# A change to a kernel

A Trainium2 kernel in raw Bass. Each change is traced through the code before it is run; then its result is given, and at the end why.

## The inputs

From the reference program:

~~~python
D_MODEL = 1024
BATCH = 1
SEQ = 256
DEPTH = 2
N_A_LAYERS = DEPTH // 2
N_B_LAYERS = DEPTH - N_A_LAYERS
PLE_DIM = 256
SSM_DIM = D_MODEL
SSM_GROUP_DIM = 16
SSM_GROUPS = SSM_DIM // SSM_GROUP_DIM
SSM_STATE = 64
SSM_CHUNK = 128
N_HEADS = 8
HEAD_DIM = 64
Q_BLOCK = 128
REL_BUCKETS = 32
REL_MAX_EXACT = REL_BUCKETS // 2
REL_MAX_DIST = 128
D_FF = 2816
CONV_WIDTH = 3
NEG_INF = -1e30
EPS = 1e-6
A_HEADS = 8
A_KV_HEADS = 2
A_WIDTH = A_HEADS * HEAD_DIM
A_KV_WIDTH = A_KV_HEADS * HEAD_DIM
IDX_HEADS = 4
IDX_DIM = 64
IDX_SCALE = (IDX_HEADS * IDX_DIM) ** -0.5
TOPK_MAX = 256
POOL_WINDOWS = (2, 4, 8, 16)
POOL_GROUP = 128
POOL_WIDTH = POOL_GROUP * len(POOL_WINDOWS)
EVEN_MIX_WIDTH = A_WIDTH + POOL_WIDTH
EVEN_IN_COLS = A_WIDTH + 2 * A_KV_WIDTH + IDX_HEADS * IDX_DIM + IDX_DIM + IDX_HEADS + POOL_WIDTH
C_HEADS = 16
C_WIDTH = C_HEADS * HEAD_DIM
D_FF_2 = -(-8 * D_MODEL // (3 * 256)) * 256
N_EVEN = (DEPTH + 1) // 2
N_ODD = DEPTH // 2
def setup_inputs(seed=0):
    out = dict(first_inputs(seed))
    for name, value in second_inputs(seed + 1).items():
        if name != "x":
            out[name + "_2"] = value
    return out
def setup_inputs(seed=0):
    import zlib
    import numpy as np
    out = dict(_drawn_inputs(seed))
    spreads = {}
    factors = {'ssm_norm': 3.835,
     'ssm_lambda_re': 8.0,
     'lambda_q1': 3.418,
     'lambda_k1': 4.62,
     'lambda_q2': 2.94,
     'lambda_k2': 4.326,
     'ple_norm': 3.691,
     'ev_q_norm_g_2': 8.0,
     'ev_k_norm_g_2': 8.0}
    for name, (base, spread) in spreads.items():
        noise = np.random.default_rng([zlib.crc32(name.encode()), seed]).standard_normal(out[name].shape)
        drawn = base * np.exp(spread * noise) if base else spread * noise
        out[name] = __import__('jax').numpy.asarray(drawn.astype(out[name].dtype))
    for name, factor in factors.items():
        out[name] = (out[name] * factor).astype(out[name].dtype)
    return out
~~~

## The kernel

This version passes the check below. Parts that the changes do not touch are left out, as marked.

~~~python
import math
from contextlib import ExitStack
import numpy as np
import concourse.bass as bass
from concourse import mybir
P = 128
D = 1024
T = 256
KT = D // P
TT = T // P
FF = 2816
STEPS = FF // (2 * P)
GROUPS, GDIM, STATE = 64, 16, 64
PAIRS = GROUPS // 2
HEADS, HD = 8, 64
SEL = 64
# ... lines 17 to 20 left out
ROUND = 1.5 * 2.0 ** 23
# ... lines 22 to 47 left out
MIX = 15264
class Count:
    def __init__(self, sem):
        self.sem, self.n, self.i, self.per = sem, 0, None, 0
# ... lines 52 to 58 left out
class Counts:
# ... lines 60 to 65 left out
    def up(self, ins, name):
        c = self.of(name)
        c.n += 1
        ins.then_inc(c.sem, 1)
    def up_and_wait(self, ins, name):
        self.up(ins, name)
        self.eng.wait_ge(self.of(name).sem, self.of(name).value())
    def tell(self, name):
        c = self.of(name)
        c.n += 1
        self.eng.sem_inc(c.sem, 1)
    def wait(self, name, k=1):
        c = self.of(name)
        c.n += k
        self.eng.wait_ge(c.sem, c.value())
# ... lines 81 to 87 left out
def program(nc, a, out):
# ... lines 89 to 91 left out
    with ctx:
        def sb(name, shape, dt=f32):
            return ctx.enter_context(nc.sbuf_tensor(name, shape, dt))
# ... lines 95 to 98 left out
        sq = sb("sq", [P, KT, T])
        par = sb("par", [P, N_COLS])
# ... lines 101 to 106 stand in the diff
        with nc.sbuf_tensor("s5_area", [P, 2, 2 * KT, T], f32) as s5_area:
            pass
        opnd = [sb(f"opnd{i}", [P, 2, KT, T], f32r) for i in range(2)] + [opnd_first]
        acc = ctx.enter_context(nc.psum_tensor("acc", [P, 4, 512], f32))
        up = [ctx.enter_context(nc.psum_tensor(f"up{i}", [P, 2, T], f32)) for i in range(2)]
        aux = [ctx.enter_context(nc.psum_tensor(f"aux{i}", [P, 512], f32)) for i in range(2)]
        eps, neg_lam, sub_g, lam_e = little[:, 0:1], little[:, 1:2], little[:, 2:3], little[:, 3:5]
        def pcol(name, lo=0, n=None):
# ... lines 115 to 120 left out
        def sem(name):
            if name not in sems:
                sems[name] = ctx.enter_context(nc.semaphore(name))
            return sems[name]
# ... lines 125 to 127 left out
        dma = {n: sem(f"dma_{n}") for n in DMAS}
        def carve(*sizes):
            at, views = 0, []
# ... lines 131 to 141 left out
        (s_cs, s_sn, s_p, s_c, s_b, s_y, s_tmat, s_prep, s_mag, s_phi, s_e, s_t, s_init) = carve(
            (PAIRS, P), (PAIRS, P), (2, 2, 2 * T), (2, PAIRS, 32), (2, KT, P), (2, T), (P,), (3, PAIRS), (PAIRS,),
            (PAIRS,), (3, PAIRS), (2, 2, 2), (2, 2))
        s_p = s_p.rearrange("p a e (k t) -> p a e k t", k=2)
        s_work = s_y.rearrange("p a (b c) -> p (a b) c", c=PAIRS)
        s_m = s5_area[:, 0].rearrange("p k t -> p (k t)").rearrange(
            "p (m e k t) -> p m e k t", m=4, e=2, k=2)
        s_raw = s5_area[:, 1].rearrange("p k t -> p (k t)").rearrange(
            "p (a b c) -> p a b c", a=4, b=PAIRS)
        (f_u, f_c, f_gg, f_h, f_pe) = carve((4, 258), (4, T), (2, T), (2, T), (4, T))
# ... lines 152 to 163 stand in the diff
        b_hi, b_lo = (v[:, START["w_in"] + 2].rearrange("p (r m c) -> p r m c", r=2, m=KT) for v in (w_hi, w_lo))
        def by_chunk(v):
            return v.rearrange("p e k (c t) -> p e (k c) t", c=2)
        def chunks(v):
            return v.rearrange("p e (c t) -> p e c t", c=2)
        def local(table, n, k):
            return table[:, 2 * n:2 * n + 2].unsqueeze(2).broadcast_to([P, 2, k, P])
        def hi(name):
            return opnd[SET[name]][:, 0]
        def lo(name):
            return opnd[SET[name]][:, 1]
        block = ctx.enter_context(nc.Block())
        @block.sync
        def _(sp):
# ... lines 178 to 197 left out
        def _(pool):
            c = Counts(pool, sem)
            def low_part(s, k=0):
                c.wait("w_hi_ready")
# ... lines 202 to 207 stand in the diff
                low_part(s)
            def sums(n):
                m, r = s_m[:, n % 3], s_m[:, 3]
# ... lines 211 to 213 left out
            def products(n):
                z = s_m[:, n % 3]
                c.wait("s5_scan")
                if n:
# ... lines 218 to 223 stand in the diff
                if n == KT:
# ... lines 225 to 239 left out
            c.wait("pool_in", 2)
            src, dst = e_u, e_pb
            for g in range(4):
                wdt = 2 ** g
                c.up_and_wait(nc.gpsimd.tensor_tensor(dst[:, g:, 16:], src[:, g:, 16:], src[:, g:, 16 - wdt:16 + T - wdt],
                                                      ALU.add), "pool_step")
                src, dst = dst, e_pa if g % 2 == 0 else e_pb
            pool.wait_ge(dma["causal"], 48)
# ... lines 248 to 250 left out
            pool.wait_ge(sem("pool_step"), c.of("pool_step").value())
# ... lines 252 to 254 left out
        def _(act):
# ... lines 256 to 258 left out
            def high_part(s, i=None):
                dyn = 0 if i is None else i
                act.wait_ge(ring_full[s % RING], dyn * 16 + 16 * (s // RING + 1))
                if s >= SPLIT:
                    act.wait_ge(sem("mm_done"), dyn * RING + (s - SPLIT + 1))
                c.up(A(w_hi[:, s % SPLIT], ring[:, s % RING], ACT.Copy), "w_hi_ready")
            def high_parts_to(s):
                while ahead[0] <= min(s, N_SLOTS - 1):
                    high_part(ahead[0])
                    ahead[0] += 1
# ... lines 269 to 273 left out
            def from_psum(name, m, src, buf, scale=1.0):
# ... lines 275 to 277 left out
                c.up_and_wait(A(b, src, ACT.Copy, scale=scale), "act_step")
                c.up(A(hi(name)[:, m], b, ACT.Copy), "hi_ready")
            def rms(tokens=False):
                nc.scalar.preload_act_table_set("natural_log_exp_and_others")
                c.wait("ssq")
                c.up_and_wait(A(rstd[:], aux[1][:, 0:T], ACT.Ln, scale=1.0 / D, bias=eps), "act_step")
                c.up(A(rstd[:], rstd[:], ACT.Exp, scale=-0.5), "rstd")
                if tokens:
                    c.up_and_wait(A(tok[:, 2:4], aux[0][:, 0:2], ACT.Ln, scale=1.0 / D, bias=eps), "act_step")
                    c.up(A(tok[:, 2:4], tok[:, 2:4], ACT.Exp, scale=-0.5), "rstd_tok")
            act.dma_start(s_prep, a["s5_par"]).then_inc(dma["s5_par"], 16)
            act.dma_start(s_tmat, a["tmat"]).then_inc(dma["s5_t"], 16)
# ... lines 290 to 302 left out
            act.dma_start(s_b, a["s5_b"]).then_inc(dma["s5_mat"], 16)
# ... lines 304 to 306 left out
            c.wait("s5_turn")
            c.up(A(w[:, 4], s_phi, ACT.Sin, scale=TWO_PI), "s5_sc")
            c.up(A(w[:, 5], s_phi, ACT.Sin, scale=TWO_PI / 2), "s5_sc")
            c.up(A(s_e[:, 2], w[:, 12], ACT.Sin, scale=TWO_PI), "s5_sc")
# ... lines 311 to 317 stand in the diff
            s5_tables(0)
            c.wait("eps")
            rms()
# ... lines 321 to 324 left out
            act.wait_ge(sem("mm_done"), 3)
            c.up(A(b_hi, s_b, ACT.Copy), "b_hi")
            c.wait("s5_c_ready")
            for m in range(KT):
                act.wait_ge(sem("up_free"), m // 2 + 1)
# ... lines 330 to 336 stand in the diff
                c.up_and_wait(A(s_y[:, 1], s_y[:, 0], ACT.Gelu_apprx_tanh), "act_step")
                c.up(A(hi("s5")[:, m], s_y[:, 1], ACT.Copy), "hi_ready")
# ... lines 339 to 342 left out
            for m in range(KT):
                s = START["glu"] + m
                high_parts_to(s + 2)
                act.wait_ge(sem("mm_done"), s + 1)
# ... lines 347 to 396 left out
            def residual(name, S):
# ... lines 398 to 413 stand in the diff
                c.wait("neg_max")
# ... lines 415 to 419 left out
            def attn_copy(n, at, per):
                nk = n % 2 + 1
                c.wait("at_ps")
                src = up[n % 2][:].rearrange("p a t -> p (a t)").rearrange("p (j k q) -> p j k q", j=per, k=4 // per)
# ... lines 424 to 435 left out
            act.dma_start(d_half, a["halves"]).then_inc(dma["halves"], 16)
# ... lines 437 to 449 stand in the diff
                    attn_copy(n - 3, d_at, 1)
                if n % 2 and 5 <= n < 2 * HEADS + 5:
                    h = (n - 5) // 2
# ... lines 453 to 466 stand in the diff
            ffn(1, "ple1")
            ple(1, ["even"])
# ... lines 469 to 471 left out
            act.dma_start(e_causal, a["causal"]).then_inc(dma["causal"], 16)
            act.dma_start(e_cnt, a["count"]).then_inc(dma["causal"], 16)
# ... lines 474 to 482 stand in the diff
                    softmax_exp(n, e_l, e_st)
# ... lines 484 to 504 left out
            for n in range(STICKS + 5):
                if n < STICKS:
                    c.wait("z_sb")
                    t = k_t[:, n % 2]
                    c.up_and_wait(A(t, k_z[:, n % 4], ACT.Abs), "act_step")
                    c.up_and_wait(A(t, t, ACT.Exp, scale=-1.0), "act_step")
# ... lines 511 to 524 left out
        def _(dve):
            c = Counts(dve, sem)
            V = nc.vector
            def step(ins):
                c.up_and_wait(ins, "dve_step")
            def low_tile(name, m, squares=True):
                c.wait("hi_ready")
# ... lines 532 to 535 left out
            def low_of(name, m, buf):
                c.wait("hi_ready")
                c.up(V.tensor_tensor(lo(name)[:, m], buf[:, m % 2], hi(name)[:, m].bitcast(f32), ALU.subtract),
                     "lo_ready")
            def add_square(m):
                c.wait("sq_ready")
                if m > 1:
                    dve.wait_ge(sem("sq_sum"), c.of("sq_sum").value())
                if m:
                    c.up(V.tensor_tensor(sq[:, 0], sq[:, 0], sq[:, m], ALU.add), "sq_sum")
            def over_rms(dst, u):
                c.up_and_wait(V.tensor_tensor(dst, up[u][:], rstd[:].unsqueeze(1).broadcast_to([P, 2, T]), ALU.mult),
                              "up_free")
# ... lines 549 to 556 left out
            c.up_and_wait(V.tensor_tensor(w[:, 1], lr, w[:, 0], ALU.mult), "s5_mu")
# ... lines 558 to 566 left out
            def s5_turns(g):
                q = slice(8 * g, 8 * g + 8)
                step(V.tensor_tensor(s_cs[:, q], s_tmat.unsqueeze(1).broadcast_to([P, 8, P]),
                                     s_phi[:, q].unsqueeze(2).broadcast_to([P, 8, P]), ALU.mult))
                less_whole_turns(s_sn[:, q], s_cs[:, q], s_sn[:, q])
                c.tell("s5_frac")
            def s5_cosines(g):
                q = slice(8 * g, 8 * g + 8)
# ... lines 575 to 580 stand in the diff
            for m in range(KT):
# ... lines 582 to 598 stand in the diff
                    step(V.tensor_scalar(w[:, 6], w[:, 6], -2.0, 1.0, ALU.mult, ALU.add))
                    step(V.tensor_tensor(w[:, 6], w[:, 6], s_mag, ALU.mult))
                    step(V.tensor_scalar(w[:, 6], w[:, 6], -1.0, None, ALU.add))
# ... lines 602 to 612 left out
                    step(V.tensor_tensor(w[:, 10], w[:, 10], w[:, 11], ALU.subtract))
                    step(V.tensor_tensor(w[:, 10], w[:, 10], w[:, 8], ALU.mult))
# ... lines 615 to 620 stand in the diff
                    fi = w[:, 10].unsqueeze(2).broadcast_to([P, PAIRS, 32])
                    step(V.tensor_tensor(t0, cr, fr, ALU.mult))
                    step(V.tensor_tensor(t1, ci, fi, ALU.mult))
                    step(V.tensor_tensor(s_c[:, 0], t0, t1, ALU.subtract))
                    step(V.tensor_tensor(t0, cr, fi, ALU.mult))
                    step(V.tensor_tensor(t1, ci, fr, ALU.mult))
# ... lines 627 to 645 stand in the diff
            def s5_scans(n):
                z = s_m[:, n % 3]
# ... lines 648 to 665 left out
            def s5_back(n):
                if n:
                    c.wait("s5_y")
                for e in range(2):
# ... lines 670 to 677 stand in the diff
                                                     ALU.mult, ALU.add), "s5_ysum")
            def s5_low(m):
                c.wait("hi_ready")
                c.up(V.tensor_tensor(lo("s5")[:, m], s_y[:, 1], hi("s5")[:, m].bitcast(f32), ALU.subtract), "lo_ready")
# ... lines 682 to 696 left out
            for m in range(KT):
# ... lines 698 to 700 left out
                c.up_and_wait(V.tensor_tensor(x[:, m], x[:, m], f_h[:, 0], ALU.add), "x_ready")
# ... lines 702 to 704 left out
            def ffn(l, end):
# ... lines 706 to 710 left out
                c.wait("rstd")
                def tile(s, k, u, i, n, parity, part):
                    dve.wait_ge(sem("mm_done"), s + k + 1 if i is None else i * 6 + (s + k + 1))
                    us = f_u[:, 0:2, 2:258]
                    if conv:
                        over_rms(us, u)
                        for t in range(2):
# ... lines 718 to 726 left out
                            ins = V.scalar_tensor_tensor(f_c[:, t], f_u[:, t, 0:256], w4[0], f_c[:, t], ALU.mult, ALU.add)
                            if t == 0:
                                c.up_and_wait(ins, "g_ready")
# ... lines 730 to 740 left out
                    c.up_and_wait(V.tensor_tensor(hl, f_h[:, 0], hh.bitcast(f32), ALU.subtract), "h_ready")
# ... lines 742 to 753 left out
                for m in range(KT):
                    if m % 2 == 0:
                        c.wait("acc_bank") if m < KT - 2 else dve.wait_ge(sem("mm_done"), S + 33)
                    c.up_and_wait(V.tensor_tensor(x[:, m], x[:, m], acc[:, m // 2, (m % 2) * T:(m % 2) * T + T],
# ... lines 758 to 767 left out
            def ple(l, ends):
                S = START[f"ple{l}"]
                u0 = BANK[f"ple{l}"]
                c.wait("rstd")
                for g in range(4):
                    b = 2 * (g % 2)
                    dve.wait_ge(sem("mm_done"), S + (0 if g == 0 else g + 1) + 1)
                    over_rms(f_u[:, b:b + 2, 2:258], (u0 + g) % 2)
                    c.tell("ple_u")
                    if g == 0:
                        dve.wait_ge(sem("mm_done"), S + 2)
# ... lines 779 to 781 left out
                    for e in range(2):
                        m = 2 * g + e
                        c.up_and_wait(V.tensor_tensor(x[:, m], x[:, m], f_c[:, b + e], ALU.add), "x_ready")
# ... lines 785 to 791 left out
            def residual(name, S, u0):
                for g in range(4):
                    dve.wait_ge(sem("mm_done"), S + g + 1)
                    for e in range(2):
                        m = 2 * g + e
                        c.up_and_wait(V.tensor_tensor(x[:, m], x[:, m], up[(u0 + g) % 2][:, e], ALU.add), "x_ready")
                        if m:
                            low_tile(name, m - 1)
                    c.tell("up_free")
                low_tile(name, KT - 1)
            def values(s, u, dst, n):
# ... lines 803 to 816 stand in the diff
                L = lbuf[:, b].rearrange("p (c k) -> p c k", c=2)[:, :, 0:nk]
                c.wait("scores")
                S2 = acc[:, 2 * b:2 * b + 2, 0:nk]
                c.up_and_wait(V.scalar_tensor_tensor(L, S2, HD ** -0.5, bias.unsqueeze(1).broadcast_to([P, 2, nk]),
# ... lines 821 to 844 left out
            S, u0 = START["kvq"], BANK["kvq"]
# ... lines 846 to 848 left out
            for g in range(4):
                values(S + g, (u0 + g) % 2, d_v[:, :, g * 256:(g + 1) * 256], 256)
                c.tell("up_free")
            c.wait("rstd")
            def diff_normed(n):
                dst = (d_k if n % 2 == 0 else d_q)[:, 2 * (n // 2):2 * (n // 2) + 2]
                c.up_and_wait(V.scalar_tensor_tensor(dst, d_tmp[:, n % 3].rearrange("p (a t) -> p a t", a=2),
                                                     pcol("qk", n % 2, 1),
# ... lines 857 to 878 stand in the diff
                                                ALU.mult, ALU.subtract), "lo_ready")
# ... lines 880 to 884 left out
            S, u0 = START["evin"], BANK["evin"]
            c.wait("rstd_tok")
            dve.wait_ge(sem("mm_done"), S + 1)
            for t in range(TT):
                step(V.tensor_scalar(e_v[:, t], up[u0 % 2][:, t, 0:P], tok[:, 2 + t:3 + t], None, ALU.mult))
                step(V.tensor_scalar(e_w[:, t], up[u0 % 2][:, t, P:P + 4], tok[:, 2 + t:3 + t], 1.0 / 16,
                                     ALU.mult, ALU.mult))
# ... lines 892 to 915 stand in the diff
                step(V.tensor_copy(sc, e_causal[:, qb, 0:nk]))
                for h in range(4):
                    rel = acc[:, h, 0:nk]
# ... lines 919 to 932 stand in the diff
                if 1 <= n <= 8:
# ... lines 934 to 941 left out
            S, u0 = START["qkv"], BANK["qkv"]
# ... lines 943 to 946 left out
            c.wait("rstd")
            for n in range(8):
                dve.wait_ge(sem("mm_done"), S + 5 + n)
# ... lines 950 to 978 left out
        def _(pe):
            c = Counts(pe, sem)
            MM = nc.tensor.matmul
# ... lines 982 to 994 left out
            def up_slot(name, s, i=None, fresh=False, tiles=2):
                slot_ready(s, i)
                o = bank(i)
                b = s % SPLIT
                for k in range(KT):
                    if fresh:
                        c.wait("hi_ready")
                        c.wait("lo_ready")
                    for m in range(tiles):
                        w = slice((2 * k + m) * P, (2 * k + m + 1) * P)
                        ins = three(o[:, m], w_hi[:, b, w], w_lo[:, b, w], hi(name)[:, k], lo(name)[:, k],
                                    k == 0 and m == 0, k == KT - 1)
                c.up(ins, "mm_done")
            def token_slot(name, s, fresh=False):
# ... lines 1009 to 1011 left out
                for k in range(KT):
                    if fresh:
                        c.wait("hi_ready")
# ... lines 1015 to 1021 left out
            def down_slot(s, ops, first, last, i=None, each=False):
                slot_ready(s, i)
                b = s % SPLIT
                for m in range(KT):
                    for k in range(2):
                        w = slice((8 * k + m) * P, (8 * k + m + 1) * P)
                        ins = three(acc[:, m // 2, (m % 2) * T:(m % 2) * T + T], w_hi[:, b, w], w_lo[:, b, w],
                                    opnd[1][:, 0, ops + k], opnd[1][:, 1, ops + k],
                                    first and k == 0 and m % 2 == 0, last and k == 1)
# ... lines 1031 to 1038 stand in the diff
                        ins = MM(aux[0][:, t:t + 1], sq[:, 0, t * P:(t + 1) * P], ones[:, 0:1], start=True, stop=True)
                c.up(ins, "ssq")
            pe.wait_ge(dma["par"], 16)
            c.wait("lam_prod")
            c.up(MM(aux[1][:, 0:2], ones, tok[:, 0:2], start=True, stop=True), "lam_sum")
# ... lines 1044 to 1050 stand in the diff
            c.wait("b_lo")
            def s5_in(n):
                m, b = n // 2, n % 2
                if n % 4 == 0:
                    c.wait("u_lo")
# ... lines 1056 to 1063 left out
            def s5_out(n):
                m, b = n // 2, n % 2
                c.wait("s5_out_pool")
                if n % 2 == 0 and m >= 2:
                    c.wait("s5_ysum")
                for part, order in ((0, (0, 1)), (1, (1, 0))):
                    for e in range(2):
                        q = 2 * b + e
                        for k in range(2):
                            ins = MM(aux[m % 2][32 * q:32 * q + 32, 0:T], s_c[:, order[k], 2 * n + e],
                                     s_p[:, part, e, k], start=(part == 0 and k == 0), stop=(part == 1 and k == 1),
# ... lines 1075 to 1089 stand in the diff
            for m in range(KT):
                up_slot("s5", S + m, fresh=(m == 0))
# ... lines 1092 to 1116 left out
            def ple(l):
# ... lines 1118 to 1120 left out
                rms()
                c.wait("pe_ready", 2)
                ins = down_slot(S + 1, 6, True, True)
# ... lines 1124 to 1134 stand in the diff
                if n >= 2:
                    c.wait("at_sb", per)
# ... lines 1137 to 1153 left out
            rms(True)
            token_slot("kv", S + 1)
            token_slot("kv", S + 2)
# ... lines 1157 to 1168 stand in the diff
                h, qb = n // 2, n % 2
                if n >= 2:
# ... lines 1171 to 1176 left out
            def diff_values(h):
                pe.wait_ge(sem("at_sb"), 2 * h + 2)
                if h >= 2:
# ... lines 1180 to 1196 stand in the diff
            assert used[0] == BANK["wo"]
            for g in range(4):
# ... lines 1199 to 1201 left out
            S = START["evin"]
# ... lines 1203 to 1226 stand in the diff
            def even_scores(n):
                h, qb = n // 2, n % 2
# ... lines 1229 to 1236 left out
            for n in range(8 + 4):
# ... lines 1238 to 1241 left out
                if n >= 5 and n % 2:
                    h = (n - 5) // 2
                    pe.wait_ge(sem("at_sb"), at0 + 4 * (h + 1))
                    if h >= 2:
                        pe.wait_ge(sem("hi_ready"), KT * UNIT["mixed"] + h - 1)
                    for e in range(2):
                        o = aux[h % 2][HD * e:HD * e + HD]
                        at = e_at[:, 2 * (h % 2) + e]
# ... lines 1250 to 1276 left out
            for n in range(STICKS + 4):
# ... lines 1278 to 1293 left out
                if n >= 4:
# ... lines 1295 to 1297 left out
                    if h % 2 == 0 and m >= 2:
                        pe.wait_ge(sem("hi_ready"), KT * UNIT["stick"] + m - 1)
# ... lines 1300 to 1310 left out
def _up(*cols):
    w = np.concatenate(cols, axis=1)
    if w.shape[1] < 256:
        w = np.pad(w, ((0, 0), (0, 256 - w.shape[1])))
    return w.reshape(KT, P, 256).transpose(1, 0, 2).reshape(P, 2048)
# ... lines 1316 to 1326 left out
def _stream(i):
# ... lines 1328 to 1341 left out
    s += [_up(c) for c in _pieces(i["attn_w_o"][0])] + ffn(1) + ple(1)
    w = i["ev_w_in_2"][0]
# ... lines 1344 to 1350 stand in the diff
    s += _ffn_slots(i["ffn_w1_2"][0], i["ffn_w3_2"][0], i["ffn_w2_2"][0])
# ... lines 1352 to 1427 left out
~~~

## The check

Each version is built for the chip and then run in the instruction-level simulator with its race detector on. The run must end, and the outputs must be finite and agree with the reference within bounds. A version can fail by a data race, a semaphore race, a deadlock, NaN or inf, wrong values, a read of memory that it has not written, or a refusal by the build. The simulator fills memory that was never written with NaN and refuses most reads of bytes that still belong to an earlier tile.

## Change 1, to the kernel above

~~~diff
--- before.py
+++ after.py
@@ -101,6 +101,8 @@
         rstd = sb("rstd", [P, T])
         tok = sb("tok", [P, 4])
         little = sb("little", [P, 8])
+        with nc.sbuf_tensor("mix_r", [P, MIX], f32r) as mix_r:
+            pass
         mix = sb("mix", [P, MIX])
         with nc.sbuf_tensor("opnd_first", [P, 2, KT, T], f32r) as opnd_first:
             pass
@@ -152,12 +154,20 @@
         (d_k, d_q, d_v, d_bias, d_tmp, d_sq, d_l, d_a, d_at, d_st, d_half) = carve(
             (KT, T), (KT, T), (TT, D), (HEADS, T), (3, 2 * T), (2, 2 * T), (2, 2 * T), (2, T),
             (2, 2 * T), (64,), (P,))
+        at = KT * T * 2 + TT * D + HEADS * T + 5 * 2 * T
+        d_sq_r = mix_r[:, at:at + 4 * T].rearrange("p (a b) -> p a b", a=2)
+        at += 2 * 2 * T + 2 * T + 2 * 2 * T + 64 + P
+        d_half_r = mix_r[:, at:at + P]
         d_oh = mix[0:33, 0:384 + HEADS]
         (e_v, e_k, e_q, e_pl, e_tmp, e_sq, e_l, e_a, e_at, e_mask, e_causal, e_w, e_rel, e_st, e_m8,
          e_out, e_cnt, e_pw, e_half, e_u, e_pa) = carve(
             (TT, P), (T,), (4, T), (3, T), (3, 2 * T), (2, 2 * T), (2, 2 * T), (2, 2 * T), (4, 2 * T),
             (2, T), (2, T), (TT, 4), (T,), (64,), (8,), (2, T), (4, T), (4, P), (P,),
             (4, 16 + T), (4, 16 + T))
+        at = 256 + 256 + 4 * T + 3 * T + 5 * 2 * T
+        e_sq_r = mix_r[:, at:at + 4 * T].rearrange("p (a b) -> p a b", a=2)
+        at += 2 * 2 * T
+        e_half_r = mix_r[:, at:at + P]
         e_pb = e_tmp.rearrange("p a b -> p (a b)")[:, 0:4 * (16 + T)].rearrange("p (a b) -> p a b", a=4)
         (k_k, k_q, k_v, k_mask, k_tri, k_z, k_t, k_b, k_a, k_out) = carve(
             (KT, T), (KT, T), (TT, D), (384,), (P,), (4, 384), (2, 384), (2, 384), (2, 384), (2, T))
@@ -202,6 +212,16 @@
                 r, b = (s + k) % RING, (s + k) % SPLIT
                 c.up(nc.gpsimd.tensor_tensor(w_lo[:, b], ring[:, r], w_hi[:, b].bitcast(f32), ALU.subtract),
                      "w_ready")
+            c.wait("s5_turn")
+            pool.wait_ge(dma["s5_t"], 16)
+            for g in range(2, 4):
+                q = slice(8 * g, 8 * g + 8)
+                c.up_and_wait(nc.gpsimd.tensor_tensor(s_cs[:, q], s_tmat.unsqueeze(1).broadcast_to([P, 8, P]),
+                                                      s_phi[:, q].unsqueeze(2).broadcast_to([P, 8, P]), ALU.mult),
+                              "pool_step")
+                c.up_and_wait(nc.gpsimd.tensor_scalar(s_sn[:, q], s_cs[:, q], ROUND, -ROUND, ALU.add, ALU.add),
+                              "pool_step")
+                c.up(nc.gpsimd.tensor_tensor(s_sn[:, q], s_cs[:, q], s_sn[:, q], ALU.subtract), "s5_frac_pool")
             c.wait("w_hi_ready")
             c.wait("w_ready")
             for s in range(1, START["glu"]):
@@ -218,6 +238,11 @@
                     c.wait("s5_y_cos")
                 c.up(nc.gpsimd.tensor_tensor(by_chunk(s_p[:, 0]), local(s_cs, n, 4), by_chunk(z), ALU.mult),
                      "s5_out_pool")
+                if n:
+                    c.wait("s5_y")
+                c.up(nc.gpsimd.tensor_tensor(chunks(s_p[:, 1, :, 1]), local(s_sn, n, 2), chunks(z[:, :, 1]), ALU.mult),
+                     "s5_out_pool")
+            c.wait("s5_tables", 4)
             for n in range(2 * KT + 1):
                 if n < 2 * KT:
                     sums(n)
@@ -311,7 +336,7 @@
             c.up(A(w[:, 13], w[:, 12], ACT.Sin, scale=TWO_PI / 2), "s5_sc")
             def s5_tables(g):
                 q = slice(8 * g, 8 * g + 8)
-                c.wait("s5_frac")
+                c.wait("s5_frac" if g < 2 else "s5_frac_pool")
                 c.up_and_wait(A(s_cs[:, q], s_sn[:, q], ACT.Sin, scale=TWO_PI / 2), "s5_sin")
                 c.up(A(s_sn[:, q], s_sn[:, q], ACT.Sin, scale=TWO_PI), "s5_sin")
                 c.up(A(s_cs[:, q], s_cs[:, q], ACT.Square), "s5_half")
@@ -330,7 +355,7 @@
                 c.up(A(hi("s5")[:, m], sq[:, m], ACT.Copy), "u_hi")
             high_parts_to(START["glu"])
             for m in range(KT):
-                if m == KT - 1:
+                if m == KT - 2:
                     act.wait_ge(sem("s5_bu"), 2 * KT)
                     high_parts_to(START["glu"] + SPLIT - 1)
                 c.wait("s5_ysum")
@@ -398,16 +423,21 @@
                 for m in range(KT):
                     high_parts_to(S + m // 2 + 2)
                     operand_tile(name, m)
-            def head_norms(n, count, raw, sqb, first):
+            def head_norms(n, count, raw, sqb, sq_r, first, banks):
                 if n < count:
                     if n >= 2:
                         act.wait_ge(sem("qk_ready"), first + n - 1)
                     c.wait("hn_raw")
-                    c.up(A(sqb[:, n % 2], raw[:, n % 3], ACT.Square), "hn_sq")
+                    c.up_and_wait(A(sqb[:, n % 2], raw[:, n % 3], ACT.Square), "act_step")
+                    if n:
+                        act.wait_ge(sem("hn_ssq"), first + n)
+                    c.up(A(sq_r[:, 0], sqb[:, n % 2], ACT.Copy), "hn_sq")
                 if 1 <= n <= count:
                     b = sqb[:, (n - 1) % 2]
                     c.wait("hn_ssq")
-                    c.up_and_wait(A(b, acc[:, (n - 1) % 2], ACT.Ln, scale=1.0 / HD, bias=eps), "hn_ln")
+                    dve_read = sem("hn_lo")
+                    act.wait_ge(dve_read, first + n)
+                    c.up_and_wait(A(b, banks[(n - 1) % 2], ACT.Ln, scale=1.0 / HD, bias=eps), "hn_ln")
                     c.up(A(b, b, ACT.Exp, scale=-0.5), "hn_rstd")
             def softmax_exp(n, lbuf, st):
                 nk = P * (n % 2 + 1)
@@ -437,13 +467,15 @@
             c.wait("bias_sb")
             act.dma_start(a["scratch"], d_sq[0:HEADS, 0, 0:384].unsqueeze(1).broadcast_to([HEADS, P, 384])).then_inc(dma["bias_w"], 16)
             rms(True)
+            act.wait_ge(dma["halves"], 16)
+            c.up(A(d_half_r, d_half, ACT.Copy), "half_r")
             act.wait_ge(dma["bias_w"], 16)
             act.dma_start(d_bias, a["scratch_toeplitz"]).then_inc(dma["bias_r"], 16)
             for n in range(8 + 1):
                 high_parts_to(S + 4 + n + 2)
-                head_norms(n, 8, d_tmp, d_sq, 0)
+                head_norms(n, 8, d_tmp, d_sq, d_sq_r, 0, [acc[:, 0], acc[:, 1]])
             high_parts_to(S + 14)
-            for n in range(2 * HEADS + 7):
+            for n in range(2 * HEADS + 9):
                 if n < 2 * HEADS:
                     softmax_exp(n, d_l, d_st)
                 if 3 <= n < 2 * HEADS + 3:
@@ -453,14 +485,14 @@
                     c.wait("pv")
                     c.up(A(sq[:, h], aux[h % 2][:, 0:T], ACT.Copy), "o_raw")
                     c.up(A(d_q[:, h], aux[h % 2][:, 0:T], ACT.Square), "o_sq")
-                if n % 2 and n >= 7:
-                    h = (n - 7) // 2
+                if n % 2 == 0 and 8 <= n < 2 * HEADS + 8:
+                    h = n // 2 - 4
                     c.wait("o_ssq")
                     c.up_and_wait(A(d_q[:, h], aux[h % 2][:, T:2 * T], ACT.Ln, scale=1.0 / P, bias=eps), "o_ln")
                     c.up(A(d_q[:, h], d_q[:, h], ACT.Exp, scale=-0.5), "o_rstd")
-                if n % 2 == 0 and n >= 8:
+                if n % 2 == 0 and n >= 10:
                     c.wait("o_norm")
-                    c.up(A(hi("diff")[:, n // 2 - 4], sq[:, n // 2 - 4], ACT.Copy, scale=sub_g), "hi_ready")
+                    c.up(A(hi("diff")[:, n // 2 - 5], sq[:, n // 2 - 5], ACT.Copy, scale=sub_g), "hi_ready")
             residual("ffn1", START["wo"])
             act.dma_start(f_pe[:, 0:2], a["p1"]).then_inc(dma["pe1"], 16)
             pe_operand(1)
@@ -474,9 +506,11 @@
             act.dma_start(e_pw, a["pool_w"]).then_inc(dma["causal"], 16)
             act.dma_start(e_half, a["halves"]).then_inc(dma["halves"], 16)
             rms(True)
+            act.wait_ge(dma["halves"], 32)
+            c.up(A(e_half_r, e_half, ACT.Copy), "half_r")
             for n in range(3 + 1):
-                high_parts_to(S + 1 + n + 2)
-                head_norms(n, 3, e_tmp, e_sq, 8)
+                high_parts_to(S + (3, 5, 6, 8)[n])
+                head_norms(n, 3, e_tmp, e_sq, e_sq_r, 8, [aux[0][:], aux[1][:]])
             high_parts_to(S + 9)
             for n in range(8 + 5):
                 if n < 8:
@@ -575,6 +609,10 @@
                 c.wait("s5_half")
                 step(V.tensor_scalar(s_cs[:, q], s_cs[:, q], -2.0, 1.0, ALU.mult, ALU.add))
                 c.tell("s5_tables")
+            def s5_u_low(g):
+                c.wait("u_hi", 2)
+                q = slice(2 * g, 2 * g + 2)
+                c.up(V.tensor_tensor(lo("s5")[:, q], sq[:, q], hi("s5")[:, q].bitcast(f32), ALU.subtract), "u_lo")
             dve.wait_ge(dma["s5_t"], 16)
             s5_turns(0)
             dve.wait_ge(dma["x"], 16)
@@ -582,17 +620,15 @@
                 low_tile("ssm", m, squares=False)
             c.wait("w_hi_ready")
             c.up(V.tensor_tensor(w_lo[:, 0], ring[:, 0], w_hi[:, 0].bitcast(f32), ALU.subtract), "w_ready")
-            for m in range(KT):
-                add_square(m)
+            c.wait("sq_ready", KT)
+            for h in (4, 2, 1):
+                c.up_and_wait(V.tensor_tensor(sq[:, 0:h], sq[:, 0:h], sq[:, h:2 * h], ALU.add), "sq_sum")
             s5_turns(1)
             c.wait("lam_exp")
             step(V.tensor_tensor(neg_lam, little[:, 4:5], little[:, 3:4], ALU.subtract))
             step(V.tensor_scalar(neg_lam, neg_lam, -LAM_INIT, None, ALU.add))
-            s5_turns(2)
-            s5_turns(3)
-            c.wait("rstd")
             for s in range(4):
-                if s == 2:
+                if s == 0:
                     c.wait("mag")
                     c.wait("s5_sc", 4)
                     step(V.tensor_tensor(w[:, 6], w[:, 5], w[:, 5], ALU.mult))
@@ -615,6 +651,9 @@
                     step(V.tensor_tensor(w[:, 13], w[:, 13], w[:, 13], ALU.mult))
                     step(V.tensor_scalar(s_e[:, 0], w[:, 13], -2.0, 1.0, ALU.mult, ALU.add))
                     step(V.tensor_scalar(s_e[:, 1], s_e[:, 2], -1.0, None, ALU.mult))
+                    c.wait("rstd")
+                if s == 2:
+                    s5_cosines(0)
                     dve.wait_ge(dma["s5_c"], 16)
                     cr, ci, t0, t1 = (s_raw[:, k] for k in range(4))
                     fr = w[:, 9].unsqueeze(2).broadcast_to([P, PAIRS, 32])
@@ -627,19 +666,21 @@
                     c.up_and_wait(V.tensor_tensor(s_c[:, 1], t0, t1, ALU.add), "s5_c_ready")
                 dve.wait_ge(sem("mm_done"), START["w_in"] + s + 1)
                 over_rms(sq[:, 2 * s:2 * s + 2], s % 2)
-            c.wait("b_hi")
-            c.up(V.tensor_tensor(b_lo, s_b, b_hi.bitcast(f32), ALU.subtract), "b_lo")
-            for g in range(4):
-                c.wait("u_hi", 2)
-                q = slice(2 * g, 2 * g + 2)
-                c.up(V.tensor_tensor(lo("s5")[:, q], sq[:, q], hi("s5")[:, q].bitcast(f32), ALU.subtract), "u_lo")
-                s5_cosines(g)
+                if s == 2:
+                    s5_cosines(1)
+                    c.wait("b_hi")
+                    c.up(V.tensor_tensor(b_lo, s_b, b_hi.bitcast(f32), ALU.subtract), "b_lo")
+                    s5_u_low(0)
+            for g in range(1, 4):
+                s5_u_low(g)
+                if g > 1:
+                    s5_cosines(g)
             def s5_products(n):
                 c.wait("s5_bu")
                 if n:
                     c.wait("s5_sum", 2)
                 if n >= 3:
-                    c.wait("s5_out_pool")
+                    c.wait("s5_out_pool", 2)
                 bu = acc[:, 2 * (n % 2):2 * (n % 2) + 2].rearrange("p e (k t) -> p e k t", t=P)
                 c.up(V.tensor_tensor(by_chunk(s_m[:, n % 3]), local(s_cs, n, 4), bu, ALU.mult), "s5_prod")
                 c.up(V.tensor_tensor(by_chunk(s_m[:, 3]), local(s_sn, n, 4), bu, ALU.mult), "s5_prod")
@@ -670,8 +711,6 @@
                     c.up(V.scalar_tensor_tensor(chunks(s_p[:, 1, e, 0].unsqueeze(1))[:, 0],
                                                 chunks(s_m[:, n % 3, e, 0].unsqueeze(1))[:, 0], -1.0,
                                                 local(s_sn, n, 2)[:, e], ALU.mult, ALU.mult), "s5_out_dve")
-                c.up(V.tensor_tensor(chunks(s_p[:, 1, :, 1]), local(s_sn, n, 2), chunks(s_m[:, n % 3, :, 1]), ALU.mult),
-                     "s5_out_dve")
             def s5_output(m):
                 dve.wait_ge(sem("s5_y"), 2 * m + 2)
                 c.up_and_wait(V.scalar_tensor_tensor(s_y[:, 0], sq[:, m], pcol("dskip", m, 1), aux[m % 2][:, 0:T],
@@ -803,14 +842,12 @@
                 dve.wait_ge(sem("mm_done"), s + 1)
                 for t in range(TT):
                     step(V.tensor_scalar(dst[:, t], up[u][:, t, 0:n], tok[:, 2 + t:3 + t], None, ALU.mult))
-            def head_norm(n, count, S, u0, tmp, last):
-                if n < count:
-                    dve.wait_ge(sem("mm_done"), S + n + 1)
-                    over_rms(tmp[:, n % 3].rearrange("p (a t) -> p a t", a=2), (u0 + n) % 2)
-                    c.tell("hn_raw")
-                if n >= 2:
-                    c.wait("hn_rstd")
-                    last(n - 2)
+            def head_raw(n, s, u, tmp, sqb, sq_r):
+                dve.wait_ge(sem("mm_done"), s + 1)
+                over_rms(tmp[:, n % 3].rearrange("p (a t) -> p a t", a=2), u)
+                c.tell("hn_raw")
+                c.wait("hn_sq")
+                c.up(V.tensor_tensor(sq_r[:, 1], sqb[:, n % 2], sq_r[:, 0].bitcast(f32), ALU.subtract), "hn_lo")
             def softmax_head(n, lbuf, st, bias):
                 nk = P * (n % 2 + 1)
                 b = n % 2
@@ -857,22 +894,26 @@
                                                      d_sq[:, n % 2].rearrange("p (a t) -> p a t", a=2),
                                                      ALU.mult, ALU.mult), "qk_ready")
             for n in range(8 + 2):
-                head_norm(n, 8, S + 4, u0 + 4, d_tmp, diff_normed)
+                if n < 8:
+                    head_raw(n, S + 4 + n, (u0 + 4 + n) % 2, d_tmp, d_sq, d_sq_r)
+                if n >= 2:
+                    c.wait("hn_rstd")
+                    diff_normed(n - 2)
             dve.wait_ge(dma["bias_r"], 16)
-            for n in range(2 * HEADS + 7):
+            for n in range(2 * HEADS + 9):
                 if n < 2 * HEADS:
                     h = n // 2
                     bias = d_bias[:, h, 0:T] if n % 2 else d_bias[:, h, P:T]
                     softmax_head(n, d_l, d_st, bias)
                 if 1 <= n <= 2 * HEADS:
                     softmax_tail(n - 1, d_l, d_a, d_st, True)
-                if n % 2 and n >= 7:
-                    h = (n - 7) // 2
+                if n % 2 and n >= 9:
+                    h = (n - 9) // 2
                     c.wait("o_raw")
                     c.wait("o_rstd")
                     c.up(V.tensor_tensor(sq[:, h], sq[:, h], d_q[:, h], ALU.mult), "o_norm")
-                if n % 2 == 0 and n >= 8:
-                    h = n // 2 - 4
+                if n % 2 == 0 and n >= 10:
+                    h = n // 2 - 5
                     dve.wait_ge(sem("o_norm"), h + 1)
                     c.wait("hi_ready")
                     c.up(V.scalar_tensor_tensor(lo("diff")[:, h], sq[:, h], sub_g, hi("diff")[:, h].bitcast(f32),
@@ -892,24 +933,20 @@
             c.tell("up_free")
             c.wait("rstd")
             def even_normed(n):
+                c.wait("hn_rstd")
                 src = e_tmp[:, n % 3].rearrange("p (a t) -> p a t", a=2)
                 bc = e_sq[:, n % 2].rearrange("p (a t) -> p a t", a=2)
                 if n == 0:
-                    step(V.tensor_copy(e_pl[:, 0], src[:, 1]))
                     c.up_and_wait(V.scalar_tensor_tensor(e_k, src[:, 0], pcol("evqk", 0, 1), bc[:, 0],
                                                          ALU.mult, ALU.mult), "qk_ready")
                 else:
                     c.up_and_wait(V.scalar_tensor_tensor(e_q[:, 2 * n - 2:2 * n], src, pcol("evqk", 1, 1), bc,
                                                          ALU.mult, ALU.mult), "qk_ready")
-            for n in range(3 + 2):
-                head_norm(n, 3, S + 1, u0 + 1, e_tmp, even_normed)
-            for b in (e_u, e_pa, e_pb):
-                step(V.memset(b[:, :, 0:16], 0.0))
-            dve.wait_ge(sem("mm_done"), S + 5)
-            over_rms(e_pl[:, 1:3], (u0 + 4) % 2)
-            c.tell("idx_ready")
-            dve.wait_ge(dma["causal"], 48)
-            for qb in range(2):
+            def pooled_slot(g):
+                dve.wait_ge(sem("mm_done"), S + 6 + g)
+                over_rms(e_u[:, 2 * g:2 * g + 2, 16:], (u0 + 5 + g) % 2)
+                c.tell("pool_in")
+            def index(qb, between):
                 nk = P * (qb + 1)
                 sc = e_mask[:, qb, 0:nk]
                 c.wait("idx_ps")
@@ -919,14 +956,28 @@
                     step(V.tensor_scalar(e_rel[:, 0:nk], rel, 0.0, e_w[:, qb, h:h + 1], ALU.max, ALU.mult))
                     step(V.tensor_tensor(sc, sc, e_rel[:, 0:nk], ALU.add))
                 c.tell("idx_read")
-                dve.wait_ge(sem("mm_done"), S + 6 + qb)
-                over_rms(e_u[:, 2 * qb:2 * qb + 2, 16:], (u0 + 5 + qb) % 2)
-                c.tell("pool_in")
-                for _ in range(SEL // 8):
+                for r in range(SEL // 8):
                     step(V.max(e_m8, sc))
                     step(V.match_replace(sc, e_m8, sc, TAKEN))
+                    if r in between:
+                        between[r]()
                 step(V.tensor_scalar(sc, sc, TAKEN / 2, NEG, ALU.is_gt, ALU.mult))
                 step(V.tensor_tensor(sc, sc, e_causal[:, qb, 0:nk], ALU.add))
+            def raw(n, s):
+                head_raw(n, S + s, (u0 + s) % 2, e_tmp, e_sq, e_sq_r)
+            raw(0, 1)
+            step(V.tensor_copy(e_pl[:, 0], e_tmp[:, 0, T:2 * T]))
+            for b in (e_u, e_pa):
+                step(V.memset(b[:, :, 0:16], 0.0))
+            dve.wait_ge(sem("mm_done"), S + 3)
+            over_rms(e_pl[:, 1:3], (u0 + 2) % 2)
+            c.tell("idx_ready")
+            dve.wait_ge(dma["causal"], 48)
+            index(0, {3: lambda: raw(1, 3), 6: lambda: even_normed(0)})
+            index(1, {1: lambda: raw(2, 4), 3: lambda: even_normed(1), 5: lambda: pooled_slot(0)})
+            even_normed(2)
+            step(V.memset(e_pb[:, :, 0:16], 0.0))
+            pooled_slot(1)
             for n in range(8 + 4):
                 if n < 8:
                     softmax_head(n, e_l, e_st, e_mask[:, n % 2, 0:P * (n % 2 + 1)])
@@ -1031,8 +1082,8 @@
                     if each and m % 2 and m < KT - 1:
                         c.up(ins, "acc_bank")
                 return ins
-            def rms(tokens=False):
-                c.wait("sq_sum", KT - 1)
+            def rms(tokens=False, adds=KT - 1):
+                c.wait("sq_sum", adds)
                 ins = MM(aux[1][:, 0:T], ones, sq[:, 0], start=True, stop=True)
                 if tokens:
                     for t in range(TT):
@@ -1044,7 +1095,7 @@
             S = START["w_in"]
             up_slot("ssm", S, fresh=True)
             c.wait("lam_exp")
-            rms()
+            rms(adds=3)
             up_slot("ssm", S + 1)
             up_slot("ssm", S + 2)
             up_slot("ssm", S + 3)
@@ -1075,15 +1126,14 @@
                                      tile_position=(0, 32 * q), skip_group_check=True)
                     if part == 0:
                         c.up(ins, "s5_y_cos")
-                        c.wait("s5_out_dve", 3)
+                        c.wait("s5_out_dve", 2)
+                        c.wait("s5_out_pool")
                 c.up(ins, "s5_y")
             s5_in(0)
             s5_in(1)
             for n in range(2 * KT + 1):
                 if n + 2 < 2 * KT:
                     s5_in(n + 2)
-                if n == 0:
-                    c.wait("s5_tables", 4)
                 if n:
                     s5_out(n - 1)
             S = START["glu"]
@@ -1124,11 +1174,13 @@
                 c.up(ins, "mm_done")
                 for g in range(1, 4):
                     up_slot(f"ple{l}", S + g + 1)
-            def head_stats(n, sqb, half):
+            def head_stats(n, sq_r, half_r, banks):
                 c.wait("hn_sq")
+                c.wait("hn_lo")
                 if n >= 2:
                     c.wait("hn_ln")
-                c.up(MM(acc[:, n % 2], half, sqb[:, n % 2], start=True, stop=True), "hn_ssq")
+                MM(banks[n % 2], half_r, sq_r[:, 0], start=True, stop=False, skip_group_check=True)
+                c.up(MM(banks[n % 2], half_r, sq_r[:, 1], start=False, stop=True, skip_group_check=True), "hn_ssq")
             def transposes(n, abuf, per):
                 nk = n % 2 + 1
                 c.wait("probs")
@@ -1157,12 +1209,12 @@
             token_slot("kv", S + 3)
             c.wait("hi_ready", 8)
             c.wait("lo_ready", 8)
-            pe.wait_ge(dma["halves"], 16)
+            c.wait("half_r")
             for n in range(8 + 1):
                 if n < 8:
                     up_slot("kv" if n % 2 == 0 else "q", S + 4 + n)
                 if n >= 1:
-                    head_stats(n - 1, d_sq, d_half)
+                    head_stats(n - 1, d_sq_r, d_half_r, [acc[:, 0], acc[:, 1]])
             c.wait("hn_ln", 2)
             c.wait("qk_ready", 8)
             def diff_scores(n):
@@ -1180,17 +1232,17 @@
                     pe.wait_ge(sem("o_ln"), h - 1)
                 ins = head_values(h, aux[h % 2], d_v[:, :, h * P:(h + 1) * P], d_at[:, h % 2], P)
                 c.up(ins, "pv")
-            for n in range(2 * HEADS + 5):
+            for n in range(2 * HEADS + 6):
                 if n < 2 * HEADS:
                     diff_scores(n)
                 if 3 <= n < 2 * HEADS + 3:
                     transposes(n - 3, d_a, 1)
-                if n % 2 and n >= 5:
-                    diff_values((n - 5) // 2)
-                if n % 2 == 0 and n >= 6:
-                    h = n // 2 - 3
+                if n % 2 and n >= 7:
+                    h = (n - 7) // 2
                     c.wait("o_sq")
                     c.up(MM(aux[h % 2][:, T:2 * T], ones, d_q[:, h], start=True, stop=True), "o_ssq")
+                if n % 2 and 5 <= n < 2 * HEADS + 5:
+                    diff_values((n - 5) // 2)
             c.wait("scores_read", 2)
             c.wait("at_sb", 2)
             S = START["wo"]
@@ -1203,24 +1255,29 @@
             assert used[0] == BANK["evin"]
             token_slot("even", S, fresh=True)
             rms(True)
-            pe.wait_ge(dma["halves"], 32)
-            for n in range(4):
-                up_slot("even", S + 1 + n)
-                if n:
-                    head_stats(n - 1, e_sq, e_half)
-            c.wait("hn_ln", 2)
-            c.wait("idx_ready")
-            c.wait("qk_ready")
-            for qb in range(2):
-                if qb:
-                    c.wait("idx_read")
+            c.wait("half_r")
+            banks = [aux[0][:], aux[1][:]]
+            up_slot("even", S + 1)
+            up_slot("even", S + 2)
+            head_stats(0, e_sq_r, e_half_r, banks)
+            def index_scores(qb):
+                c.wait("idx_read" if qb else "idx_ready")
                 for h in range(4):
                     r = slice(HD * (h % 2), HD * (h % 2) + HD)
                     ins = MM(acc[:, h, 0:P * (qb + 1)],
                              e_pl[r, 1 + h // 2, qb * P:(qb + 1) * P], e_pl[r, 0, 0:P * (qb + 1)],
                              start=True, stop=True)
                 c.up(ins, "idx_ps")
-                up_slot("even", S + 5 + qb)
+            index_scores(0)
+            up_slot("even", S + 3)
+            index_scores(1)
+            up_slot("even", S + 4)
+            head_stats(1, e_sq_r, e_half_r, banks)
+            up_slot("even", S + 5)
+            head_stats(2, e_sq_r, e_half_r, banks)
+            up_slot("even", S + 6)
+            c.wait("hn_ln", 2)
+            c.wait("qk_ready")
             c.wait("qk_ready", 2)
             c.wait("idx_read")
             pe.wait_ge(sem("up_free"), BANK["evout"])
@@ -1344,7 +1401,7 @@
     q, k, v, qi, ki, wi, u = (w[:, a:b] for a, b in [(0, 512), (512, 640), (640, 768), (768, 1024), (1024, 1088),
                                                      (1088, 1092), (1092, 1604)])
     q = np.concatenate([q[:, c * 64:(c + 1) * 64] for t in range(4) for c in (t, t + 4)], axis=1)
-    s += [_up(v, wi), _up(k, ki, ki), _up(q[:, :256]), _up(q[:, 256:]), _up(qi), _up(u[:, :256]), _up(u[:, 256:])]
+    s += [_up(v, wi), _up(k, ki, ki), _up(qi), _up(q[:, :256]), _up(q[:, 256:]), _up(u[:, :256]), _up(u[:, 256:])]
     w = i["ev_w_out_2"][0]
     w = np.concatenate([w[c * 64:(c + 1) * 64] for t in range(4) for c in (t, t + 4)] + [w[512:]], axis=0)
     s += [_up(c) for c in _pieces(w)]
~~~

### Trace

1. The hunks in order.
 - `mix_r`: an f32r alias of `mix`, with views `d_sq_r`, `d_half_r`, `e_sq_r`, `e_half_r`.
 - Pool: computes turns for groups 2 and 3 into `s_cs`/`s_sn` and signals `s5_frac_pool`; a second product per `n` on `s5_out_pool`; takes the wait on `s5_tables` 4.
 - ACT: `s5_tables` chooses its semaphore by group; the high-part prefetch moves to `KT - 2`; `head_norms` gains a copy into `sq_r` and waits on `hn_ssq` and `hn_lo`; `half_r` copies; the diff tail is shifted.
 - DVE: `s5_u_low`, a tree of square sums, moved S5 work, `head_raw` in place of `head_norm`, and `index` with work between rounds.
 - PE: `rms(adds=3)`, two-part `head_stats`, a shifted diff tail, a new even order.
 - Stream: `qi` moves to third among the even slots.

2. Aliases. Is `d_sq_r` over live bytes? Its offset is 4096 + 2048 + 2048 + 2560 = 10752, the start of `d_l` (1024 elements), which is first used in the later softmax loop. `d_half_r` starts at 10752 + 1024 + 512 + 1024 + 64 + 128 = 13504, just past `d_half`, and ends at 13632, under 15264. `e_sq_r` is at 512 + 1792 + 2560 = 4864, the start of `e_l`; `e_half_r` is at 5888, the start of `e_a`. Softmax fills `e_l` and `e_a` after `even_normed(2)`, which waits `hn_rstd`, which follows `hn_ssq`. The views are placed soundly.

3. Square sums. `for h in (4, 2, 1)` raises `sq_sum` three times, and PE calls `rms(adds=3)`. The counts match.

4. S5 counts. `s5_out_pool` now rises twice per `n`; PE waits once at the start of `s5_out` and once after part 0, and DVE waits 2. `s5_out_dve` falls from 3 to 2 on both sides. `s5_frac` is told twice by DVE for g = 0, 1, and `s5_frac_pool` twice by Pool for g = 2, 3. `s5_tables` is told four times, and Pool waits for all 4 before its loop. Part of the ACT order around `s5_tables(1)` is left out, so the exact place of `s5_cosines(1)` against it is not judged.

5. Operands of the new `head_stats`. `half_r` and `sq_r` are both f32r. `sq_r[:, 0]` is written by an ACT copy and `sq_r[:, 1]` by a DVE subtract before PE waits `hn_sq` and `hn_lo`. The output is 512 fp32, one bank; the first part has `start=True`, the second `start=False`. By the Trainium skill's PSUM page that opens the group and accumulates in it. Legal.

6. Reuse of `sq_r` and `sqb`. ACT writes `sq_r[:, 0]` for `n` after `hn_ssq` ≥ first + n, so after PE read pass n-1. The Ln over `sqb[:, (n - 1) % 2]` waits `hn_lo` ≥ first + n, so after DVE read it. No race there.

7. Now the diff loop by hand, with first = 0. Two new blocking lines meet an old one. DVE's `head_raw` ends with `c.wait("hn_sq")` and then the subtract. ACT's `head_norms` keeps `if n >= 2: act.wait_ge(sem("qk_ready"), first + n - 1)` ahead of the Square that leads to `hn_sq`.
 - n = 0: DVE tells `hn_raw` = 1 and waits `hn_sq` ≥ 1. ACT squares, copies, `hn_sq` = 1. DVE raises `hn_lo` = 1. PE gives `hn_ssq` = 1 after slot S+5.
 - n = 1: DVE tells `hn_raw` = 2 and waits `hn_sq` ≥ 2. ACT passes `hn_ssq` ≥ 1, gives `hn_sq` = 2, then Ln and Exp, `hn_rstd` = 1. DVE raises `hn_lo` = 2. `if n >= 2` is false, so `diff_normed` has not run and `qk_ready` = 0.
 - n = 2: DVE runs `head_raw(2)`: `hn_raw` = 3, then it waits `hn_sq` ≥ 3. ACT enters `head_norms(2)` and waits `qk_ready` ≥ 0 + 2 - 1 = 1.

8. Can anything else raise `qk_ready` to 1? The printed increments are in `diff_normed` and `even_normed`, both on DVE. `diff_normed(0)` stands after `head_raw(2)` in the same iteration (`if n >= 2: c.wait("hn_rstd"); diff_normed(n - 2)`), so DVE has not reached it. The even ones come later still, as does their offset `first` = 8, which confirms that exactly 8 counts come from the diff loop. Can `hn_sq` reach 3 another way? Its only increment is the ACT copy behind the `qk_ready` wait. Both waits block their in-order streams, so the two engines wait on each other.

9. Was this circle there before? The old `head_norm` told `hn_raw`, then waited only `hn_rstd` and ran `last(n - 2)`; it never waited `hn_sq`. DVE could therefore give `qk_ready` while ACT held its Square. The new DVE wait makes the circle on every schedule.

10. The even loop, for contrast: `even_normed(0)` runs at round 6 of `index(0)`, and `raw(2, 4)` at round 1 of `index(1)`. ACT's n = 2 wait, `qk_ready` ≥ 9, is already met there. `raw(1, 3)` needs `hn_ssq` ≥ 9 from `head_stats(0)`, which PE issues before `index_scores(0)`. Slots agree with the reordered stream: `qi` is S+2, read at `mm_done` S+3, and `q` is S+3 and S+4. `e_pb`, which lies over `e_tmp`, is cleared after `even_normed(2)` and before the second `pool_in`. That path is sound but never reached.

11. The diff tail: PE now issues `o_ssq` for `(n-7)//2` at odd n ≥ 7, up to n = 21, giving 8; ACT handles even n from 8 to 22, also 8; `hi_ready` takes even n from 10 to 24, 8 again, on both ACT and DVE. The trip counts agree.

12. Weighing: nothing in the printed S5 lines fails before the diff head norms. The circle at n = 2 between DVE (`hn_sq` ≥ 3) and ACT (`qk_ready` ≥ 1) depends on no timing. The forecast is that the run stops there in a deadlock.

Verdict before the run: it deadlocks (chance of passing: 4 in 100).

### Result

The version deadlocked.

~~~text
DeadlockException: Deadlock detected!
simulate(): machine quiescent with 8 timeline(s) still parked — deadlock:
  Core 0: ACT waits for DVE, DVE waits for ACT.
  The program has branches, so an instruction said to be still to come may never run.
  Core 0: ACT is stuck at I-852 (EventSemaphore, just before kernel.py:431): qk_ready (Sem172) is 0 and must be >= 1. DVE I-3443 (TensorScalarPtr, kernel.py:892) would add 1, but comes 1 instruction after I-3441, where DVE is stuck; 10 more instructions would add to it.
  Core 0: DVE is stuck at I-3441 (TensorTensor, kernel.py:850): hn_sq (Sem167) is 2 and must be >= 3. ACT I-856 (Activation, kernel.py:434) would add 1, but comes 3 instructions after I-852, where ACT is stuck; 8 more instructions would add to it.
  Core 0: SP is stuck at I-13084 (FusedRegOps, just before kernel.py:189): w_ready (Sem121) is 59 and must be >= 60. PL I-319 (TensorTensor, kernel.py:213) adds 1 on each pass of its loop, and PL is stuck in that loop at I-335; 21 more instructions would add to it.
  Core 0: PL is stuck at I-335 (TensorTensor, kernel.py:213): w_hi_ready (Sem126) is 59 and must be >= 60. ACT I-864 (Activation, kernel.py:289) would add 1, but comes 8 instructions after I-852, where ACT is stuck; 89 more instructions would add to it.
  Core 0: PE is stuck at I-8071 (EventSemaphore, just before kernel.py:1182): hn_sq (Sem167) is 2 and must be >= 3. ACT I-856 (Activation, kernel.py:434) would add 1, but comes 3 instructions after I-852, where ACT is stuck; 
~~~

## Trying a fix

Steps 7 and 8 of the trace found this circle: ACT I-852 is its `qk_ready` >= 1, DVE I-3441 its `hn_sq` >= 3, inside `head_raw(2)`. The repair must run `diff_normed(n - 2)` before `head_raw(n)`, keeping the wait that protects `d_sq`.

~~~diff
--- before.py
+++ after.py
@@ -895,9 +895,9 @@
                                                      ALU.mult, ALU.mult), "qk_ready")
             for n in range(8 + 2):
-                if n < 8:
-                    head_raw(n, S + 4 + n, (u0 + 4 + n) % 2, d_tmp, d_sq, d_sq_r)
                 if n >= 2:
                     c.wait("hn_rstd")
                     diff_normed(n - 2)
+                if n < 8:
+                    head_raw(n, S + 4 + n, (u0 + 4 + n) % 2, d_tmp, d_sq, d_sq_r)
             dve.wait_ge(dma["bias_r"], 16)
             for n in range(2 * HEADS + 9):
~~~

At iteration n, DVE needs `hn_rstd` >= n - 1. ACT gives it in iteration n - 1, where `hn_lo` >= n - 1 comes from `head_raw(n - 2)`, already run. Then `qk_ready` reaches n - 1 and the Square may proceed. All counts stay, and `d_tmp` slots n - 2 and n differ modulo 3. The even order and the shifted diff tail trace soundly, but neither has run yet, and a hidden fault there is the remaining risk. Chance of passing: 82 in 100.

The patched version passed the check.

The patched version passed, on the simulator only and not on a chip. It cures the fault: the `qk_ready` guard and every count remain. It gives up an overlap, since `over_rms` and `hn_raw` of n now also wait for `hn_rstd` and `diff_normed(n - 2)`, though only `c.wait("hn_sq")` had to come after them. The even path needs no such change: `even_normed(0)` precedes `raw(2, 4)`. The try's sentence that the repair must run `diff_normed(n - 2)` before `head_raw(n)` was therefore too strict: between the tell of `hn_raw` and `c.wait("hn_sq")` would also break the circle.

## Why change 1 failed

Two in-order streams may not each wait for a signal that the other issues only after its own blocked wait; that is what the two lines of the message show. The `qk_ready` guard also stood in the passing kernel, where DVE waited only `hn_rstd` after `hn_raw`, never `hn_sq`, so `last(n - 2)` could always release ACT. A chip would hang too (not run): the hang guide of the Trainium skill names unsatisfiable semaphore waits as a usual cause.

The trace in hindsight. The forecast of a deadlock before the first run was right. Step 7 decided it, with step 8 excluding any other source of `qk_ready` or `hn_sq`. One phrase in step 7 is false: "Two new blocking lines meet an old one". The circle has one new blocking line, `c.wait("hn_sq")`; the subtract after it adds no wait of its own, and the message names it (I-3441, a TensorTensor) because it carries the `hn_sq` wait. The offsets 10752, 13504, 13632, 4864 and 5888 recount correctly, as do the 8 trips for each part of the tail. The patched version keeps the views, the S5 counts, the even order and the tail, and it passed, which bears out steps 2 to 6, 10 and 11 for the simulator. Step 4 left the place of `s5_cosines(1)` open because of left-out lines.

To carry over. When a change adds a wait on another engine's result, list the waits that engine makes before it signals. No signal that those waits need may stand behind the new wait, directly or through a third engine. In a pipelined loop, also run by hand the first trip on which a buffer-reuse guard becomes active.
